# A change to a kernel

A Trainium2 kernel in Tile. Each change is traced through the code before it is run; then its result is given, and at the end why.

## The inputs

From the reference program:

~~~python
D_MODEL = 1024
BATCH = 1
SEQ = 2048
DEPTH = 1
DEC_BATCH = 8
DEC_SEQ = 16
PAST_LEN = 128
CHUNK = 64
GDN_HEADS = 4
GDN_HEAD_DIM = 128
GDN_WIDTH = GDN_HEADS * GDN_HEAD_DIM
SC_WIDTH = D_MODEL - GDN_WIDTH
GDN_CONV = 4
SC_CONV = 3
D_FF = -(-8 * D_MODEL // (3 * 256)) * 256
EPS = 1e-6
OFF_QKV = 3 * GDN_WIDTH
OFF_Z = OFF_QKV + GDN_WIDTH
OFF_B = OFF_Z + GDN_HEADS
OFF_A = OFF_B + GDN_HEADS
OFF_SB = OFF_A + SC_WIDTH
OFF_SC = OFF_SB + SC_WIDTH
IN_DIM = OFF_SC + SC_WIDTH
kernel_name = 'hybrid_gdn_shortconv_stream_step'
_drawn_inputs = setup_inputs
def setup_inputs(seed: int = 0) -> dict:
    key = jax.random.key(seed)
    ks = jax.random.split(key, 24)
    f32 = jnp.float32
    def nrm(k, shape, scale):
        return jax.random.normal(k, shape, f32) * scale
    def gain(k, shape):
        return 1.0 + 0.02 * jax.random.normal(k, shape, f32)
    dt = jnp.exp(jax.random.uniform(ks[9], (DEPTH, GDN_HEADS), f32, np.log(1e-3), np.log(1e-1)))
    return {
        'x_prompt': nrm(ks[0], (BATCH, SEQ, D_MODEL), 1.0),
        'x_sample': nrm(ks[1], (DEC_BATCH, DEC_SEQ, D_MODEL), 1.0),
        'cache_gdn_conv': nrm(ks[2], (DEPTH, DEC_BATCH, GDN_CONV - 1, 3 * GDN_WIDTH), 1.0),
        'state_gdn': nrm(ks[3], (DEPTH, DEC_BATCH, GDN_HEADS, GDN_HEAD_DIM, GDN_HEAD_DIM), 0.05),
        'cache_sc_conv': nrm(ks[4], (DEPTH, DEC_BATCH, SC_CONV - 1, SC_WIDTH), 1.0),
        'norm_mix_pre': gain(ks[5], (DEPTH, D_MODEL)),
        'w_in': nrm(ks[6], (DEPTH, D_MODEL, IN_DIM), D_MODEL ** -0.5),
        'conv_qkv_w': nrm(ks[7], (DEPTH, GDN_CONV, 3 * GDN_WIDTH), GDN_CONV ** -0.5),
        'a_log': jnp.log(jax.random.uniform(ks[8], (DEPTH, GDN_HEADS), f32, 1.0, 16.0)),
        'dt_bias': dt + jnp.log(-jnp.expm1(-dt)),
        'gdn_norm_w': gain(ks[10], (DEPTH, GDN_HEAD_DIM)),
        'conv_sc_w': nrm(ks[11], (DEPTH, SC_CONV, SC_WIDTH), SC_CONV ** -0.5),
        'w_o': nrm(ks[12], (DEPTH, D_MODEL, D_MODEL), D_MODEL ** -0.5),
        'norm_mix_post': gain(ks[13], (DEPTH, D_MODEL)),
        'norm_ffn_pre': gain(ks[14], (DEPTH, D_MODEL)),
        'w_gate': nrm(ks[15], (DEPTH, D_MODEL, D_FF), D_MODEL ** -0.5),
        'w_up': nrm(ks[16], (DEPTH, D_MODEL, D_FF), D_MODEL ** -0.5),
        'w_down': nrm(ks[17], (DEPTH, D_FF, D_MODEL), D_FF ** -0.5),
        'norm_ffn_post': gain(ks[18], (DEPTH, D_MODEL)),
    }
def setup_inputs(seed=0):
    import zlib
    import numpy as np
    out = dict(_drawn_inputs(seed))
    spreads = {}
    factors = {'gdn_norm_w': 5.744, 'norm_mix_post': 3.327, 'norm_ffn_pre': 3.429, 'norm_ffn_post': 5.037}
    for name, (base, spread) in spreads.items():
        noise = np.random.default_rng([zlib.crc32(name.encode()), seed]).standard_normal(out[name].shape)
        drawn = base * np.exp(spread * noise) if base else spread * noise
        out[name] = __import__('jax').numpy.asarray(drawn.astype(out[name].dtype))
    for name, factor in factors.items():
        out[name] = (out[name] * factor).astype(out[name].dtype)
    return out
~~~

## The kernel

This version passes the check below. Parts that the changes do not touch are left out, as marked.

~~~python
from contextlib import ExitStack
import numpy as np
import concourse.bass as bass
import concourse.tile as tile
from concourse import mybir
from concourse._compat import with_exitstack
F32 = mybir.dt.float32
F32R = mybir.dt.float32r
BF16 = mybir.dt.bfloat16
AF = mybir.ActivationFunctionType
ALU = mybir.AluOpType
PSUM = bass.MemoryType.PSUM
DRAM = bass.MemoryType.DRAM
P = 128
D = 1024
KD = D // P
H = 4
DFF = 2816
NF = DFF // P
NT = 17
SAMPLE = 16
NS = 8
LS = 16
EPS = 1e-6
NEG = -1.0e30
GROUPS = [[0, 1, 16], [2, 3, 4], [5, 6, 7], [8, 9, 10], [11, 12, 13], [14, 15]]
MAXT = max(len(g) for g in GROUPS)
W1 = MAXT * P
TLS = True
O_SPLIT = 14
NPD, NPT, NPG = 3, 2, 2
NR, NKV = 3, 3
NWB = 12
NDA = 6
NDR = 4
NWE = 2
NSP = 2
NDW = 21
FGROUPS = [list(range(0, 6)), list(range(6, 12)), list(range(12, 17))]
FPLACE = {t: (gi, i) for gi, g in enumerate(FGROUPS) for i, t in enumerate(g)}
FCHUNKS = [range(0, 4), range(4, 8), range(8, 12), range(12, 16), range(16, 22)]
FCH = {f: (ch, kk) for ch, c in enumerate(FCHUNKS) for kk, f in enumerate(c)}
CONSTS = {"ident": (0, 128), "ones": (128, 256), "tri_p": (256, 384), "tri_s": (384, 512),
          "blk_s": (512, 640), "smask": (640, 648), "neg_p": (648, 776), "neg_s": (776, 904)}
NCONST = 904
def shape_constants():
    c = np.zeros((P, NCONST), np.float32)
    i = np.arange(P)
    c[:, 0:128] = np.eye(P)
    c[:, 128:256] = 1.0
    c[:, 256:384] = i[:, None] <= i[None, :]
    same = (i[:, None] // LS) == (i[None, :] // LS)
    c[:, 384:512] = same & (i[:, None] <= i[None, :])
    c[:, 512:640] = same
    c[:, 648:776] = np.where(c[:, 256:384] > 0, 0.0, NEG)
    c[:, 776:904] = np.where(c[:, 384:512] > 0, 0.0, NEG)
    c[:, 640:648] = (i[:, None] // LS) == np.arange(NS)[None, :]
    return c
# ... lines 59 to 87 left out
):
    nc = tc.nc
    V, A, G, T = nc.vector, nc.scalar, nc.gpsimd, nc.tensor
    const = ctx.enter_context(tc.tile_pool(name="const", bufs=1))
    dram = ctx.enter_context(tc.tile_pool(name="dram", bufs=1, space=DRAM))
    mixd = [dram.tile([P, KD, P], F32, name=f"mixd{t}") for t in range(NT)]
    wsplit = [dram.tile([P, 2, KD, P], F32, name=f"wsplit{j}") for j in range(28)]
    hTd = [dram.tile([P, KD, len(g) * P], F32, name=f"hTd{gi}") for gi, g in enumerate(FGROUPS)]
    partd = [[dram.tile([len(g) // 2, P, 7, len(c) // 2, P], F32, name=f"partd{gi}_{ch}") for ch, c in enumerate(FCHUNKS)]
             for gi, g in enumerate(FGROUPS)]
    lastd = [dram.tile([P, 2, len(c) // 2, P], F32, name=f"lastd{ch}") for ch, c in enumerate(FCHUNKS)]
    fsplit = [dram.tile([P, 7, 2, 512], F32, name=f"fsplit{f}") for f in range(NF)]
    x2d = [dram.tile([P, D], F32, name=f"x2d{t}") for t in range(NT)]
    cst = const.tile([P, NCONST], F32, name="cst")
    nc.scalar.dma_start(out=cst[:, 0:256], in_=consts[:, 0:256])
    late = lambda: nc.scalar.dma_start(out=cst[:, 256:], in_=consts[:, 256:])
    ident, ones, tri_p, tri_s, blk_s, smask, neg_p, neg_s = (cst[:, a:b] for a, b in CONSTS.values())
    vec = const.tile([P, 17], F32, name="vec")
# ... lines 106 to 109 left out
    neghalf = const.tile([P, 4 * MAXT], F32, name="neghalf")
    V.memset(neghalf, -0.5)
    def rstd(small, ss, n, scale, eps, tag):
        m = small.tile([P, n], F32, tag=tag + "m", name=tag + "m")
        V.tensor_scalar(out=m, in0=ss, scalar1=scale, scalar2=eps, op0=ALU.mult, op1=ALU.add)
        r = small.tile([P, n], F32, tag=tag + "r", name=tag + "r")
        G.tensor_tensor(out=r, in0=m, in1=neghalf[:, :n], op=ALU.pow)
        return r
    def mm3(ps, pairs):
        n = len(pairs)
        for i, (l, r) in enumerate(pairs):
            T.matmul(ps, l, r, start=(i == 0), stop=(i == n - 1))
    ps_o = ExitStack()
    ps_p = ctx.enter_context(ExitStack())
    with ExitStack() as ph:
        psd = ps_p.enter_context(tc.tile_pool(name="psd", bufs=NPD, space=PSUM))
        pst = ps_p.enter_context(tc.tile_pool(name="pst", bufs=NPT, space=PSUM))
        gp = ph.enter_context(tc.tile_pool(name="gdn", bufs=1))
        wk = ph.enter_context(tc.tile_pool(name="wk", bufs=1))
        small = ph.enter_context(tc.tile_pool(name="small", bufs=2))
        def obank():
            return pso.tile([P, 512], F32, tag="o", name="obank")
        def tbank():
            return pst.tile([P, 512], F32, tag="t", name="tbank")
        def bank():
            return psg.tile([P, 512], F32, tag="g", name="gbank")
        S = gp.tile([P, H, P], F32, tag="S", name="S_init", bufs=2)
        V.memset(S, 0.0)
        junk = gp.tile([P, D // 2], BF16, name="junk")
        junkv = gp.tile([P, D // 2], BF16, name="junkv")
        junkq = gp.tile([P, P], BF16, name="junkq")
        junko = gp.tile([P, P], BF16, name="junko")
        inner = ph.enter_context(ExitStack())
        psg = inner.enter_context(tc.tile_pool(name="psg", bufs=NPG, space=PSUM))
        pso = inner.enter_context(tc.tile_pool(name="pso", bufs=8 - NPD - NPT - NPG, space=PSUM))
        dp = inner.enter_context(tc.tile_pool(name="dp", bufs=1))
        hp = inner.enter_context(tc.tile_pool(name="hp", bufs=KD + 3))
        wp = inner.enter_context(tc.tile_pool(name="wp", bufs=2))
        cp = inner.enter_context(tc.tile_pool(name="cp", bufs=2))
        def spread(r, n):
            c = n * P
            rg = small.tile([P, W1], F32, tag="rg", name="rg", bufs=1)
            V.tensor_mul(rg[:, :c].rearrange("p (t i) -> p t i", t=n), ident.unsqueeze(1).broadcast_to([P, n, P]),
                         r.unsqueeze(2).broadcast_to([P, n, P]))
            ps = tbank()
            T.matmul(ps[:, :c], ones, rg[:, :c], start=True, stop=True)
            rb = small.tile([P, W1], F32, tag="rb", name="rb", bufs=1)
            A.copy(rb[:, :c], ps[:, :c])
            return rb
        def x_prep(tiles):
            n = len(tiles)
            c = n * P
            ss = small.tile([P, MAXT], F32, tag="xss", name="xss")
            s2 = small.tile([P, MAXT], F32, tag="xs2", name="xs2")
            for i, t in enumerate(tiles):
                for q in range(2):
                    xt = cp.tile([P, D // 2], F32, tag="x", name="xt")
# ... lines 167 to 176 left out
            for k in range(KD):
                xk = cp.tile([P, W1], F32, tag="xk", name="xk", bufs=3)
# ... lines 179 to 181 left out
                h = hp.tile([P, W1], F32R, tag="hi", name="hi")
                l = hp.tile([P, W1], F32R, tag="lo", name="lo")
# ... lines 184 to 189 left out
        def x_first(tiles):
# ... lines 191 to 194 left out
            for k in range(KD):
                raw = ubuf[k] if k < len(ubuf) else gp.tile([P, H, P], F32, tag="dt", name="dt", bufs=2 * MAXT)
# ... lines 197 to 199 left out
                xk = cp.tile([P, W1], F32, tag="xk", name="xk", bufs=3)
# ... lines 201 to 212 left out
            for k in range(KD):
                raw = raws[k]
                V.tensor_mul(raw, raw, rb[:, :c])
                l = hp.tile([P, W1], F32R, tag="lo", name="lo")
                h = hp.tile([P, W1], F32R, tag="hi", name="hi")
# ... lines 218 to 223 left out
        def gate_prep(tiles, hi, lo):
# ... lines 225 to 228 left out
            mm3(ps[:16, :c], [(wba[:, k, :], v[k][:, :c]) for k in range(KD) for v in (hi, lo)])
            bsb = small.tile([16, W1], F32, tag="bsb", name="bsb", bufs=1)
            A.activation(bsb[:, :c], ps[:16, :c], AF.Identity, scale=gsct[:, 0:1], bias=gbia[:, 0:1])
            ps = tbank()
            for i in range(n):
                T.transpose(ps[:, i * 16:(i + 1) * 16], bsb[:, i * P:(i + 1) * P], ident[:16, :16])
            def sm(nm, w=4 * MAXT):
                return small.tile([P, w], F32, tag=nm, name=nm)
            m = n * 8
            yv, mx, ab, e, u, l, cr, ru, sp = (sm(nm, 8 * MAXT) for nm in
                                               ("yv", "mx", "ab", "ee", "uu", "ll", "cr", "ru", "sp"))
            ps3 = ps[:, :16 * n].rearrange("p (t c) -> p t c", c=16)
            y3 = yv[:, :m].rearrange("p (t c) -> p t c", c=8)
            V.tensor_copy(y3, ps3[:, :, 0:8])
            V.tensor_add(y3, y3, ps3[:, :, 8:16])
            V.tensor_scalar_max(mx[:, :m], yv[:, :m], 0.0)
            V.scalar_tensor_tensor(ab[:, :m], yv[:, :m], -1.0, yv[:, :m], op0=ALU.mult, op1=ALU.max)
            A.activation(e[:, :m], ab[:, :m], AF.Exp, scale=-1.0)
            V.tensor_scalar_add(u[:, :m], e[:, :m], 1.0)
# ... lines 248 to 282 left out
            rw = small.tile([4 * MAXT, P], F32, tag="rw", name="rw", bufs=1)
            V.tensor_scalar_mul(rw[:m], ps[:m, :P], -1.0)
            grow = dram.tile([4 * MAXT, P], F32, name=f"grow{tiles[0]}")
            nc.scalar.dma_start(out=grow[:m], in_=rw[:m])
            dts = []
            for i, t in enumerate(tiles):
                dt = gp.tile([P, H, P], F32, tag="dt", name="dt", bufs=2 * MAXT)
# ... lines 290 to 297 left out
        def weights(j, gi):
            w2 = wp.tile([P, 2, KD, P], F32R, tag="w2", name="w2", bufs=3)
# ... lines 300 to 304 left out
            for q in range(2):
                c = slice(4 * q, 4 * q + 4)
                wr = wp.tile([P, KD // 2, P], F32, tag="wr", name="wr", bufs=3)
# ... lines 308 to 315 left out
        def project(j, hi, lo, c):
            jj, wh, wl = pending.pop(0)
            assert jj == j
            ps = psd.tile([P, 512], F32, tag="d", name="dbank")
            pairs = []
            for k in range(KD):
                pairs += [(wh[:, k, :], hi[k][:, :c]), (wh[:, k, :], lo[k][:, :c]), (wl[:, k, :], hi[k][:, :c])]
            mm3(ps[:, :c], pairs)
            fetch()
            return ps
        order = [(j, gi) for gi in range(len(GROUPS)) for j in range(28)]
        pending = []
        def fetch():
            if order:
                j, gi = order.pop(0)
                pending.append((j, *weights(j, gi)))
        def taps(acc, raw, w, n, cols):
            for d in range(n - 1):
                V.scalar_tensor_tensor(acc, raw(d), w[:, d:d + 1], acc, op0=ALU.mult, op1=ALU.add)
        def conv_qkv(tiles, ci, ps, dst):
# ... lines 336 to 340 left out
            acc = cp.tile([P, W1], F32, tag="acc", name="acc", bufs=3)
            if npr:
                R = cp.tile([P, 3 + W1], F32, tag="R", name="R", bufs=NR)
# ... lines 344 to 348 left out
            if npr < n:
                Rs = cp.tile([P, NS, 3 + LS], F32, tag="Rs", name="Rs")
# ... lines 351 to 356 left out
        def sumsq(ps, n, nm):
            ss = small.tile([P, n], F32, tag=nm, name=nm)
            for i in range(n):
                A.activation(junkq, ps[:, i * P:(i + 1) * P], AF.Square, accum_out=ss[:, i:i + 1])
            return ss
        def qkv_stage(tiles, hi, lo, gt, pool):
            n = len(tiles)
            c = n * P
            kt = pool.tile([P, H, MAXT, P], F32, tag="kt", name="kt")
            vt = pool.tile([P, H, MAXT, P], F32, tag="vt", name="vt")
            kT, qT, ssq = [], [], []
            sb = gt["sb"].rearrange("p (t h) -> p t h", h=H)
            for h in range(H):
                raw = cp.tile([P, W1], F32, tag="kvT", name="kraw", bufs=NKV)
# ... lines 371 to 382 left out
                o = pool.tile([P, W1], F32, tag="kT", name="kT", bufs=H)
                A.copy(o[:, :c], ps[:, :c])
                kT.append(o)
            for h in range(H):
                raw = cp.tile([P, W1], F32, tag="kvT", name="vraw", bufs=NKV)
# ... lines 388 to 393 left out
            for h in range(H):
                o = pool.tile([P, W1], F32, tag="qT", name="qT", bufs=H)
# ... lines 396 to 402 left out
        def z_stage(tiles, hi, lo, gt):
            c = len(tiles) * P
            sz = gp.tile([P, H, W1], F32, tag="sz", name="sz")
            for h in range(H):
                ps = project(12 + h, hi, lo, c)
                A.activation(sz[:, h, :c], ps[:, :c], AF.Silu)
            gt["sz"] = sz
        def sc_stage(tiles, hi, lo):
# ... lines 411 to 414 left out
            for b in range(4):
                w = scw[:, b, :]
                pC = project(16 + 3 * b, hi, lo, c)
                cs = cp.tile([P, W1], F32, tag="cs", name="cs")
                A.copy(cs[:, :c], pC[:, :c])
                pH = project(17 + 3 * b, hi, lo, c)
                acc = cp.tile([P, W1], F32, tag="acc", name="acc", bufs=3)
                if npr:
                    u = cp.tile([P, 3 + W1], F32, tag="R", name="u", bufs=NR)
# ... lines 424 to 428 left out
                if npr < n:
                    us = cp.tile([P, NS, 3 + LS], F32, tag="Rs", name="us")
# ... lines 431 to 437 left out
                yo = cp.tile([P, W1], F32, tag="cs", name="yo")
# ... lines 439 to 441 left out
        def pair_stage(tiles, gi, gt):
            n = len(tiles)
            sa = dram.tile([MAXT, 4, H, 32, 32], F32, name=f"sa{gi}")
            sT = dram.tile([MAXT, 4, H, 32, 32], F32, name=f"sT{gi}")
            sU = dram.tile([MAXT, 4, H, 32, 32], F32, name=f"sU{gi}")
            gt["AU"], gt["QK"] = [], gt["dt"]
            for i in range(n):
# ... lines 449 to 454 left out
                au = gp.tile([P, H, P], F32, tag="AU", name="AU", bufs=MAXT)
# ... lines 456 to 462 left out
            As = wk.tile([P, NS * (P + LS)], F32, tag="As", name="As")[:, :1024].rearrange("p (j i) -> p j i", j=32)
            Ts = wk.tile([P, NS * (P + LS)], F32, tag="Ts", name="Ts")[:, :1024].rearrange("p (j i) -> p j i", j=32)
            nc.sync.dma_start(out=As[:m], in_=sa[:n].rearrange("t b h j i -> (t b h) j i"))
            V.memset(Ts[:m], 0.0)
            V.memset(Ts[:m].rearrange("p i j -> p (i j)")[:, 0:1024:33], 1.0)
            for j in range(31):
                pr = wk.tile([P, 256], F32, tag="pr", name="pr")
# ... lines 470 to 478 left out
        def level_stage(tiles, gt):
            gt["U"] = []
            for i, t in enumerate(tiles):
                s = t == SAMPLE
                U = ubuf[MAXT] if s else ubuf[i]
# ... lines 484 to 493 left out
                xs = wk.tile([P, H, 64], F32, tag="xs", name="xs")
# ... lines 495 to 516 left out
                xs = wk.tile([P, H, 64], F32, tag="xs", name="xs")
# ... lines 518 to 522 left out
        h4 = lambda a: a.rearrange("p (h d) -> p h d", h=H)
        def bc(a):
            return a.unsqueeze(2).broadcast_to([P, H, P])
        def out_stage(t, i, o, gt):
            sso = small.tile([P, H], F32, tag="sso", name="sso")
            for h in range(H):
                A.activation(junko, o[:, h, :], AF.Square, accum_out=sso[:, h:h + 1])
            e = small.tile([P, H], F32, tag="sqe", name="sqe")
            for h in range(H):
                V.tensor_scalar(out=e[:, h:h + 1], in0=gt["ssq"][h][:, i:i + 1], scalar1=EPS, scalar2=P * P * EPS,
                                op0=ALU.add, op1=ALU.mult)
            V.tensor_add(e, e, sso)
            f = rstd(small, e, H, 1.0 / P, 0.0, "of")
            V.tensor_mul(o, o, bc(f))
            ps = obank()
            for h in range(H):
                T.transpose(ps[:, h * P:(h + 1) * P], o[:, h, :], ident)
            ot = wk.tile([P, H, P], F32, tag="ot", name="ot")
            V.scalar_tensor_tensor(ot, h4(ps), g_hd, gt["sz"][:, :, i * P:(i + 1) * P], op0=ALU.mult, op1=ALU.mult)
            nc.scalar.dma_start(out=mixd[t][:, 0:4, :], in_=ot)
        def chunk_stage(t, i, gt, S):
# ... lines 544 to 548 left out
            r = wk.tile([P, H, P], F32, tag="r", name="r")
# ... lines 550 to 552 left out
            U = gt["U"][i]
            for h in range(H):
                T.matmul(ps[:, h * P:(h + 1) * P], U[:, h, :], r[:, h, :], start=True, stop=True)
            yt = wk.tile([P, H, P], F32, tag="yt", name="yt")
            A.copy(yt, h4(ps))
            kl = wk.tile([P, H, P], F32, tag="kl", name="kl")
# ... lines 559 to 562 left out
            Sn = gp.tile([P, H, P], F32, tag="S", name="S", bufs=2)
# ... lines 564 to 569 left out
            o = wk.tile([P, H, P], F32, tag="o", name="o")
# ... lines 571 to 577 left out
        def sample_stage(t, i, gt):
            c0, c1 = i * P, (i + 1) * P
            kz = wk.tile([P, NS * (P + LS)], F32, tag="As", name="kz").rearrange("p (s x) -> p s x", s=NS)
            qz = wk.tile([P, NS * (P + LS)], F32, tag="Ts", name="qz").rearrange("p (s x) -> p s x", s=NS)
            G.memset(kz, 0.0)
            G.memset(qz, 0.0)
            kl = wk.tile([P, H, P], F32, tag="kl", name="kls")
            G.tensor_tensor(out=kl, in0=gt["kt"][:, :, i, :], in1=bc(gt["tl"][:, 4 * i:4 * i + 4]), op=ALU.mult)
            neG = small.tile([P, H], F32, tag="neG", name="neG")
            V.tensor_scalar_mul(neG, gt["eG"][:, 4 * i:4 * i + 4], -1.0)
            r = wk.tile([P, H, P], F32, tag="r", name="rs")
            yt = wk.tile([P, H, P], F32, tag="yt", name="yts")
            o = wk.tile([P, H, P], F32, tag="o", name="os")
            for h in range(H):
                st = wk.tile([P, NS, P], F32, tag="st", name="st", bufs=2)
                tc.keep_in_program_order(nc.sync.dma_start(out=st, in_=state[:, h].rearrange("s k v -> k s v")))
                G.tensor_copy(kz[:, :, 0:LS], gt["kT"][h][:, c0:c1].rearrange("p (s l) -> p s l", s=NS))
                G.tensor_copy(qz[:, :, 0:LS], gt["qT"][h][:, c0:c1].rearrange("p (s l) -> p s l", s=NS))
                kf, qf = kz.rearrange("p s x -> p (s x)"), qz.rearrange("p s x -> p (s x)")
                psk, psq = bank(), bank()
                for s in range(NS):
                    T.matmul(psk[:, :P], kf[:, s * P:(s + 1) * P], st[:, s, :], start=(s == 0), stop=(s == NS - 1))
                for s in range(NS):
                    T.matmul(psq[:, :P], qf[:, s * P:(s + 1) * P], st[:, s, :], start=(s == 0), stop=(s == NS - 1))
                V.scalar_tensor_tensor(r[:, h, :], psk[:, :P], neG[:, h:h + 1], gt["vt"][:, h, i, :],
                                       op0=ALU.mult, op1=ALU.add)
                V.tensor_scalar_mul(o[:, h, :], psq[:, :P], gt["eG"][:, 4 * i + h:4 * i + h + 1])
                ps = bank()
                T.matmul(ps[:, :P], gt["U"][i][:, h, :], r[:, h, :], start=True, stop=True)
                A.copy(yt[:, h, :], ps[:, :P])
                ps = bank()
                T.matmul(ps[:, :P], gt["QK"][i][:, h, :], yt[:, h, :], start=True, stop=True)
                V.tensor_add(o[:, h, :], o[:, h, :], ps[:, :P])
                for q in range(2):
                    ye = wk.tile([P, 4, P], F32, tag="ye", name="ye")
                    V.tensor_mul(ye, yt[:, h, :].unsqueeze(1).broadcast_to([P, 4, P]), bc(smask[:, 4 * q:4 * q + 4]))
                    ps = bank()
                    T.matmul(ps, kl[:, h, :], ye.rearrange("p s v -> p (s v)"), start=True, stop=True)
                    sq = st[:, 4 * q:4 * q + 4, :]
                    V.tensor_mul(sq, sq, bc(gt["eLs"][:, NS * h + 4 * q:NS * h + 4 * q + 4]))
                    V.tensor_add(sq, sq, h4(ps))
                nc.scalar.dma_start(out=state_s[:, h].rearrange("s k v -> k s v"), in_=st)
            out_stage(t, i, o, gt)
        ubuf = [gp.tile([P, H, P], F32, name=f"ubuf{i}") for i in range(MAXT + 1)]
        hi, lo = x_first(GROUPS[0])
        fetch()
        late()
        cw = gp.tile([P, 12, 4], F32, name="cw")
        scw = gp.tile([P, 4, 3], F32, name="scw")
        nc.scalar.dma_start(out=cw, in_=conv_w)
        nc.scalar.dma_start(out=scw, in_=sc_w)
        cch = gp.tile([P, 12, NS, 3], F32, name="cch")
        sch = gp.tile([P, 4, NS, 2], F32, name="sch")
        nc.scalar.dma_start(out=cch, in_=cache_c)
        nc.scalar.dma_start(out=sch, in_=cache_s)
        hist = gp.tile([P, 12, 3], F32, name="hist")
        shist = gp.tile([P, 4, 2], F32, name="shist")
        G.memset(hist, 0.0)
        G.memset(shist, 0.0)
        al = gp.tile([P, 4], F32, name="al")
        nega = gp.tile([P, 4], F32, name="nega")
# ... lines 639 to 641 left out
        gsct = gp.tile([16, 1], F32, name="gsct")
        nc.scalar.dma_start(out=gsct, in_=gsc)
        gbia = gp.tile([16, 1], F32, name="gbia")
        V.memset(gbia, 0.0)
        nc.scalar.dma_start(out=gbia[4:8, :], in_=gates[1].unsqueeze(1))
        wba_r = gp.tile([P, KD, 8], F32, name="wba_r")
        nc.scalar.dma_start(out=wba_r, in_=w_ba)
        wba = gp.tile([P, KD, 16], F32R, name="wba")
        A.copy(wba[:, :, 0:8], wba_r)
        V.tensor_sub(wba[:, :, 8:16], wba_r, wba[:, :, 0:8].bitcast(F32))
        for u in ubuf:
            G.memset(u, 0.0)
        for gi, tiles in enumerate(GROUPS):
# ... lines 655 to 661 left out
            for i, t in enumerate(tiles):
                if t == SAMPLE:
                    sample_stage(t, i, gt)
                else:
                    S = chunk_stage(t, i, gt, S)
# ... lines 667 to 674 left out
        op = ps_o.enter_context(tc.tile_pool(name="op", bufs=1, reuse_waits="tile", side="right"))
        pft = ps_p.enter_context(tc.tile_pool(name="pft", bufs=3, space=PSUM, reuse_waits="tile"))
        gpost = op.tile([P, D], F32, name="gpost")
        nc.sync.dma_start(out=gpost, in_=rows_[0].partition_broadcast(P))
        ojunk = op.tile([P, 512], BF16, name="ojunk")
        woh, wol = [], []
        for k in range(KD):
            wr = op.tile([P, D], F32, tag="xo", name="wor", bufs=2)
            nc.sync.dma_start(out=wr, in_=w_o[k])
            wh = op.tile([P, D], F32R, name=f"woh{k}")
            wl = op.tile([P, D], F32R, name=f"wol{k}")
# ... lines 686 to 689 left out
        def o_tile(t):
            mr = op.tile([P, KD, P], F32, tag="mr", name="mr")
            nc.sync.dma_start(out=mr, in_=mixd[t])
            xt = op.tile([P, D], F32, tag="xo", name="xo", bufs=2)
            nc.sync.dma_start(out=xt, in_=x[t])
            pss = [psd.tile([P, 512], F32, tag="d", name="dbank"), tbank()]
            for kh in range(2):
                mh = op.tile([P, KD // 2, P], F32R, tag="mh", name="mh", bufs=3)
                ml = op.tile([P, KD // 2, P], F32R, tag="ml", name="ml", bufs=3)
# ... lines 699 to 707 left out
            ss = op.tile([P, 4], F32, tag="oss", name="oss", bufs=2)
# ... lines 709 to 721 left out
            hx = op.tile([P, D], F32, tag="hx", name="hx")
            V.tensor_scalar_mul(hx, xt, r)
            ht = op.tile([P, KD, P], F32, tag="ht", name="ht")
            for n in range(2):
                ps = pft.tile([P, 512], F32, tag="t", name="ftbank")
# ... lines 727 to 736 left out
    def fbank():
        i = nbank[0] % 8
        nbank[0] += 1
        pool, tag = (psd, "d") if i < NPD else (pst, "t") if i < NPD + NPT else (pft, "t")
        return pool.tile([P, 512], F32, tag=tag, name="fbank")
    dring, dprep, cast = {}, [], []
    def down_chunk(ch):
        c = len(FCHUNKS[ch]) // 2
        def load(q):
            r = []
            for f in (FCHUNKS[ch][2 * q], FCHUNKS[ch][2 * q + 1]):
                t = dr.tile([P, D], F32, tag="dr", name="dr", bufs=4)
                nc.sync.dma_start(out=t, in_=w_dn[f])
                r += [t[:, :512], t[:, 512:]]
            return r
        def part(i, q):
# ... lines 753 to 764 left out
            w = pool.tile([P, 2, 512], F32R, tag="dw", name="dw", bufs=b)
# ... lines 766 to 771 left out
        for lo in range(0, c, 2):
# ... lines 773 to 780 left out
    def prep_step(n):
        for _ in range(n):
            if dprep:
                try:
                    next(dprep[0])
                except StopIteration:
                    dprep.pop(0)
    dorder = range(len(FCHUNKS))
    late = ctx.enter_context(ExitStack())
    KH = KD // 2
    PARTS = ("B11", "T3", "T1", "T2", "B21", "T4", "B22")
    HW = max(len(g) for g in FGROUPS) * P // 2
    with ExitStack() as ph:
        fp = ph.enter_context(tc.tile_pool(name="fp", bufs=1, reuse_waits="tile"))
        def ffn_load(gi, fs):
            hw = len(FGROUPS[gi]) * P // 2
            for k in range(KD):
                h = fs.tile([P, 2 * HW], F32, tag="h", name="fh", bufs=KD)
                nc.sync.dma_start(out=h[:, :2 * hw], in_=hTd[gi][:, k, :])
                yield h
        def blocks(gi, hs, k):
            hw = len(FGROUPS[gi]) * P // 2
            return hs[k][:, :hw], hs[k][:, hw:2 * hw], hs[KH + k][:, :hw], hs[KH + k][:, hw:2 * hw]
        def ffn_sums(gi, hs, fs):
            hw = len(FGROUPS[gi]) * P // 2
            t3 = []
            for k in range(KH):
                b11, b12, b21, b22 = blocks(gi, hs, k)
                t3.append(fs.tile([P, HW], F32, tag="t3", name="ft3", bufs=KH)[:, :hw])
                V.tensor_sub(t3[k], b22, b12)
                V.tensor_sub(b12, b12, b11)
            return t3
        def ffn_prep(gi, hs, t3, X, names):
            hw = len(FGROUPS[gi]) * P // 2
            for nm in names:
                X[nm] = ([], [])
                for k in range(KH):
# ... lines 818 to 823 left out
                    if gi == 1 and nm == "B11":
                        h = fd.tile([P, HW], F32R, tag="xh", name="xh", bufs=KH)
                        l = fe.tile([P, 512], F32R, tag="s" + "ABCD"[k], name="xl")
                    else:
                        h = fp.tile([P, HW], F32R, tag=f"xh{nm}{k}", name="xh")
                        l = fp.tile([P, HW], F32R, tag=f"xl{nm}{k}", name="xl")
# ... lines 830 to 835 left out
        FIRST, REST = PARTS[:4], PARTS[4:]
        with tc.tile_pool(name="fs", bufs=1, reuse_waits="tile") as fs:
            hs = list(ffn_load(0, fs))
            hid = ffn_prep(0, hs, ffn_sums(0, hs, fs), {}, PARTS)
        fe = ph.enter_context(tc.tile_pool(name="fe", bufs=1, reuse_waits="tile"))
        nw, early, wl = [0], [], []
        def wpair():
            if early:
                return op.tile([P, 2, 512], F32R, tag=early.pop(0), name="fw")
            pool, b = (fe, NWE) if nw[0] % NWB < NWE else (fb, NWB - NWE)
            nw[0] += 1
            return pool.tile([P, 2, 512], F32R, tag="w", name="fw", bufs=b)
        def gu_weights(gi, f):
            rg = fe.tile([P, D], F32, tag="rg", name="rg", bufs=2)
            ru = fe.tile([P, D], F32, tag="ru", name="ru", bufs=2)
# ... lines 851 to 858 left out
            else:
                nc.sync.dma_start(out=rg, in_=w_gu[f, 0].rearrange("p k c -> p (k c)"))
                wl[:] = [nc.sync.dma_start(out=ru, in_=w_gu[f, 1].rearrange("p k c -> p (k c)"))]
                s = [fe.tile([P, 512], F32, tag=nm, name=nm) for nm in ("sA", "sB", "sC", "sD")]
# ... lines 863 to 878 left out
        def ffetch(n=7):
            if n == 7 and not forder:
                return
            if not fpend or len(fpend[-1][2]) == 7:
                gi, f = forder.pop(0)
                fpend.append((gi, f, [], gu_weights(gi, f)))
            for _ in range(n):
                fpend[-1][2].append(next(fpend[-1][3]))
        def product(ps, w, b, first):
            wh, wl = w
            bh, bl = b
            hw = ps.shape[-1]
            for k in range(KH):
                c = slice(k * P, (k + 1) * P)
                for ci, (w_, b_) in enumerate(((wh, bh), (wh, bl), (wl, bh))):
                    T.matmul(ps, w_[:, c], b_[k][:, :hw], start=(first and k == 0 and ci == 0),
                             stop=(k == KH - 1 and ci == 2), skip_group_check=not first)
        def gu_start(gi, f, X):
            hw = len(FGROUPS[gi]) * P // 2
            g_, f_, W, _ = fpend[0]
            assert (g_, f_) == (gi, f)
            banks = [fbank()[:, :hw] for _ in range(4)]
            for b, w, nm in zip(banks, W, ("B11", "T3", "T1", "T2")):
                product(b, w, X[nm], True)
            return banks
# ... lines 904 to 911 left out
        fb = ph.enter_context(tc.tile_pool(name="fb", bufs=1, reuse_waits="tile"))
        side = ExitStack()
        fd = side.enter_context(tc.tile_pool(name="fd", bufs=1, reuse_waits="tile", side="right"))
        ffetch(5 - NWE)
        def gate_up(gi, f, X, banks):
# ... lines 917 to 919 left out
            def ct(nm):
                return fb.tile([P, HW], F32, tag=nm, name=nm)[:, :hw]
# ... lines 922 to 948 left out
            if kk % 2 == 0:
                a11 = fb.tile([P, HW], F32, tag="a11", name="a11", bufs=2)
                a21 = fb.tile([P, HW], F32, tag="a21", name="a21", bufs=2)
                held[gi] = a11, a21
                v1, v2 = a11[:, :hw], a21[:, :hw]
            else:
                a11, a21 = held[gi]
                pt = fb.tile([P, 6, HW], F32, tag="pt", name="pt")
# ... lines 957 to 977 left out
        for gi in range(len(FGROUPS)):
# ... lines 979 to 983 left out
            for f in range(NF):
# ... lines 985 to 994 left out
                elif f == 10:
                    side.close()
                    dr = late.enter_context(tc.tile_pool(name="dr", bufs=1, reuse_waits="tile", side="right"))
                    c = len(FCHUNKS[0]) // 2
                    a = dr.tile([P, 2, c * P], F32, name="ar0")
                    nc.sync.dma_start(out=a, in_=partd[0][0][0, :, 0:2].rearrange("p i q c -> p i (q c)"))
                    first_parts = [dr.tile([P, 2, c * P], F32R, name=f"as0{i}") for i in range(2)]
# ... lines 1002 to 1008 left out
    with ExitStack() as ph:
        dn = ph.enter_context(tc.tile_pool(name="dn", bufs=1, reuse_waits="tile"))
        MC = max(len(c) for c in FCHUNKS)
        def acc_add(dst, ps, eng=V):
            if eng is V:
                V.tensor_add(dst, dst, ps)
            else:
                G.tensor_tensor(out=dst, in0=dst, in1=ps, op=ALU.add)
        def rows(u):
            gi, j = u
            g, hw = FGROUPS[gi][0] * P, len(FGROUPS[gi]) * P // 2
            n = P if j < len(FGROUPS[gi]) // 2 else 64
            return [(g + j * P, n), (g + hw + j * P, n)]
        yr = y.rearrange("t p d -> (t p) d")
        def load_x2(xt, p0, r0, n):
            while n:
                t, o = divmod(r0, P)
                m = min(n, P - o)
                nc.sync.dma_start(out=xt[p0:p0 + m], in_=x2d[t][o:o + m])
                p0, r0, n = p0 + m, r0 + m, n - m
        def split(v, e, first=False):
            n = v.shape[-1]
            a = dn.tile([P, 2, MC * P // 2], F32R, tag="as", name="as", bufs=NDA)
            ins = A.copy(a[:, 0, :n], v)
            if first:
                cast[:] = [ins]
            e.tensor_tensor(out=a[:, 1, :n], in0=v, in1=a[:, 0, :n].bitcast(F32), op=ALU.subtract)
            return a
        def load_parts(src, lo, hi):
            n = src.shape[-2] * P
            a = dn.tile([P, 4, MC * P // 2], F32, tag="ar", name="ar", bufs=3)
            nc.sync.dma_start(out=a[:, :hi - lo, :n], in_=src[:, lo:hi].rearrange("p i q c -> p i (q c)"))
            return [a[:, i, :n] for i in range(hi - lo)]
        def product(ps, ch, a, i, start):
            c = len(FCHUNKS[ch]) // 2
            while (ch, i, c - 1) not in dring:
                prep_step(1)
            for q in range(c):
                w = dring[ch, i, q]
                for ci, (x_, y_) in enumerate(((0, 0), (0, 1), (1, 0))):
                    T.matmul(ps, a[:, x_, q * P:(q + 1) * P], w[:, y_], start=(start and q == 0 and ci == 0),
                             stop=(q == c - 1 and ci == 2), skip_group_check=True)
        def finish(v, places):
            xt = dr.tile([P, D], F32, tag="dr", name="xr", bufs=4)
            for p0, (r0, n) in places:
                load_x2(xt, p0, r0, n)
            ss = dn.tile([P, 2], F32, tag="ss2", name="fss2", bufs=2)
# ... lines 1056 to 1065 left out
        def evac(dst, ps, ch):
            if ch == 0:
                A.copy(dst, ps)
            else:
                acc_add(dst, ps)
        def down_pair(ch, u, last):
# ... lines 1072 to 1077 left out
            if u not in acc:
                acc[u] = dn.tile([P, 4, 512], F32, name=f"acc{gi}_{j}")
# ... lines 1080 to 1097 left out
        def down_single(ch, u):
            src = lastd[ch]
            a1, a2 = load_parts(src, 0, 2)
            if u not in acc:
                acc[u] = dn.tile([P, 2, 512], F32, name="accs")
# ... lines 1103 to 1118 left out
        for ch, chunk in enumerate(FCHUNKS):
            end = ch == len(FCHUNKS) - 1
            if ch == 1:
                gpo = dn.tile([P, D], F32, name="gpo")
                nc.sync.dma_start(out=gpo, in_=rows_[1].partition_broadcast(P))
                junk = dn.tile([P, 512], BF16, name="junkd")
# ... lines 1125 to 1133 left out
def pack(i):
# ... lines 1135 to 1157 left out
    a["vecs"] = np.concatenate([f["norm_mix_pre"][0].reshape(KD, P).T, f["norm_ffn_pre"][0].reshape(KD, P).T,
                                f["gdn_norm_w"][0].reshape(1, P).T], axis=1)
    a["rows"] = np.concatenate([f["norm_mix_post"], f["norm_ffn_post"]])
    a["gates"] = np.concatenate([f["a_log"], f["dt_bias"]])
    a["gsc"] = np.array(([-1.0] * 4 + [1.0] * 4) * 2, np.float32).reshape(16, 1)
    a["consts"] = shape_constants()
    return {k: np.ascontiguousarray(v) for k, v in a.items()}
_OUTS = [("y", (NT, P, D)), ("conv_p", (P, 12, 3)), ("sc_p", (P, 4, 2)), ("state_p", (P, H, P)),
         ("conv_s", (P, 12, NS, 3)), ("sc_s", (P, 4, NS, 2)), ("state_s", (NS, H, P, P))]
def kernel(**inputs):
# ... lines 1168 to 1171 left out
    for name, a in pack(inputs).items():
        arrays[f"in_{name}"] = a
        args.append(nc.dram_tensor(f"in_{name}", a.shape, mybir.dt.from_np(a.dtype), kind="ExternalInput").ap())
    for name, shape in _OUTS:
        args.append(nc.dram_tensor(f"out_{name}", shape, F32, kind="ExternalOutput").ap())
# ... lines 1177 to 1191 left out
~~~

## The check

Each version is built for the chip and then run in the instruction-level simulator with its race detector on. The run must end, and the outputs must be finite and agree with the reference within bounds. A version can fail by a data race, a semaphore race, a deadlock, NaN or inf, wrong values, a read of memory that it has not written, or a refusal by the build. The simulator fills memory that was never written with NaN and refuses most reads of bytes that still belong to an earlier tile. Tile gives a tile its slot at its first write; tiles of one tag take their slots in the order in which the code first writes them, while other ready work may be reordered; a deadlock over slots is found when the kernel is built.

## Change 1, to the kernel above

~~~diff
--- before.py
+++ after.py
@@ -41,8 +41,9 @@
 FCHUNKS = [range(0, 4), range(4, 8), range(8, 12), range(12, 16), range(16, 22)]
 FCH = {f: (ch, kk) for ch, c in enumerate(FCHUNKS) for kk, f in enumerate(c)}
 CONSTS = {"ident": (0, 128), "ones": (128, 256), "tri_p": (256, 384), "tri_s": (384, 512),
-          "blk_s": (512, 640), "smask": (640, 648), "neg_p": (648, 776), "neg_s": (776, 904)}
-NCONST = 904
+          "blk_s": (512, 640), "smask": (640, 648), "neg_p": (648, 776), "neg_s": (776, 904),
+          "pick": (904, 912), "half": (912, 914)}
+NCONST = 914
 def shape_constants():
     c = np.zeros((P, NCONST), np.float32)
     i = np.arange(P)
@@ -54,6 +55,8 @@
     c[:, 512:640] = same
     c[:, 648:776] = np.where(c[:, 256:384] > 0, 0.0, NEG)
     c[:, 776:904] = np.where(c[:, 384:512] > 0, 0.0, NEG)
+    c[:, 904:912] = (i[:, None] % 32 < 8) & (i[:, None] % 8 == np.arange(8)[None, :])
+    c[:, 912:914] = (i[:, None] // LS) % 2 == np.arange(2)[None, :]
     c[:, 640:648] = (i[:, None] // LS) == np.arange(NS)[None, :]
     return c
 @with_exitstack
@@ -101,7 +104,7 @@
     cst = const.tile([P, NCONST], F32, name="cst")
     nc.scalar.dma_start(out=cst[:, 0:256], in_=consts[:, 0:256])
     late = lambda: nc.scalar.dma_start(out=cst[:, 256:], in_=consts[:, 256:])
-    ident, ones, tri_p, tri_s, blk_s, smask, neg_p, neg_s = (cst[:, a:b] for a, b in CONSTS.values())
+    ident, ones, tri_p, tri_s, blk_s, smask, neg_p, neg_s, pick, half = (cst[:, a:b] for a, b in CONSTS.values())
     vec = const.tile([P, 17], F32, name="vec")
     nc.scalar.dma_start(out=vec, in_=vecs)
     g_pre = vec[:, 0:8]
@@ -226,21 +229,21 @@
             npr = sum(t != SAMPLE for t in tiles)
             c = n * P
             ps = tbank()
-            mm3(ps[:16, :c], [(wba[:, k, :], v[k][:, :c]) for k in range(KD) for v in (hi, lo)])
-            bsb = small.tile([16, W1], F32, tag="bsb", name="bsb", bufs=1)
-            A.activation(bsb[:, :c], ps[:16, :c], AF.Identity, scale=gsct[:, 0:1], bias=gbia[:, 0:1])
+            for k in range(KD):
+                for q, v in enumerate((hi, lo)):
+                    r = slice(32 * (2 * (k % 2) + q), 32 * (2 * (k % 2) + q) + 32)
+                    T.matmul(ps[r, :c], wba[:, k, :], v[k][:, :c].bitcast(F32), start=(k < 2), stop=(k >= KD - 2))
+            bsb = small.tile([P, W1], F32, tag="bsb", name="bsb", bufs=1)
+            A.activation(bsb[:, :c], ps[:, :c], AF.Identity, scale=gsct[:, 0:1], bias=gbia[:, 0:1])
             ps = tbank()
             for i in range(n):
-                T.transpose(ps[:, i * 16:(i + 1) * 16], bsb[:, i * P:(i + 1) * P], ident[:16, :16])
+                T.matmul(ps[:, i * 8:(i + 1) * 8], bsb[:, i * P:(i + 1) * P], pick, start=True, stop=True)
             def sm(nm, w=4 * MAXT):
                 return small.tile([P, w], F32, tag=nm, name=nm)
             m = n * 8
             yv, mx, ab, e, u, l, cr, ru, sp = (sm(nm, 8 * MAXT) for nm in
                                                ("yv", "mx", "ab", "ee", "uu", "ll", "cr", "ru", "sp"))
-            ps3 = ps[:, :16 * n].rearrange("p (t c) -> p t c", c=16)
-            y3 = yv[:, :m].rearrange("p (t c) -> p t c", c=8)
-            V.tensor_copy(y3, ps3[:, :, 0:8])
-            V.tensor_add(y3, y3, ps3[:, :, 8:16])
+            V.tensor_copy(yv[:, :m], ps[:, :m])
             V.tensor_scalar_max(mx[:, :m], yv[:, :m], 0.0)
             V.scalar_tensor_tensor(ab[:, :m], yv[:, :m], -1.0, yv[:, :m], op0=ALU.mult, op1=ALU.max)
             A.activation(e[:, :m], ab[:, :m], AF.Exp, scale=-1.0)
@@ -460,8 +463,8 @@
                     r = slice(32 * b, 32 * b + 32)
                     nc.sync.dma_start(out=sa[i, b].rearrange("h j i -> j h i"), in_=au[r, :, r])
             m = n * 16
-            As = wk.tile([P, NS * (P + LS)], F32, tag="As", name="As")[:, :1024].rearrange("p (j i) -> p j i", j=32)
-            Ts = wk.tile([P, NS * (P + LS)], F32, tag="Ts", name="Ts")[:, :1024].rearrange("p (j i) -> p j i", j=32)
+            As = wk.tile([P, 1024], F32, tag="As", name="As").rearrange("p (j i) -> p j i", j=32)
+            Ts = wk.tile([P, 1024], F32, tag="Ts", name="Ts").rearrange("p (j i) -> p j i", j=32)
             nc.sync.dma_start(out=As[:m], in_=sa[:n].rearrange("t b h j i -> (t b h) j i"))
             V.memset(Ts[:m], 0.0)
             V.memset(Ts[:m].rearrange("p i j -> p (i j)")[:, 0:1024:33], 1.0)
@@ -577,10 +580,11 @@
             return Sn
         def sample_stage(t, i, gt):
             c0, c1 = i * P, (i + 1) * P
-            kz = wk.tile([P, NS * (P + LS)], F32, tag="As", name="kz").rearrange("p (s x) -> p s x", s=NS)
-            qz = wk.tile([P, NS * (P + LS)], F32, tag="Ts", name="qz").rearrange("p (s x) -> p s x", s=NS)
-            G.memset(kz, 0.0)
-            G.memset(qz, 0.0)
+            kf = wk.tile([P, NS * 32], F32, tag="kz", name="kz")
+            qf = wk.tile([P, NS * 32], F32, tag="qz", name="qz")
+            kz, qz = (a.rearrange("p (s x) -> p s x", s=NS) for a in (kf, qf))
+            G.memset(kf, 0.0)
+            G.memset(qf, 0.0)
             kl = wk.tile([P, H, P], F32, tag="kl", name="kls")
             G.tensor_tensor(out=kl, in0=gt["kt"][:, :, i, :], in1=bc(gt["tl"][:, 4 * i:4 * i + 4]), op=ALU.mult)
             neG = small.tile([P, H], F32, tag="neG", name="neG")
@@ -593,12 +597,12 @@
                 tc.keep_in_program_order(nc.sync.dma_start(out=st, in_=state[:, h].rearrange("s k v -> k s v")))
                 G.tensor_copy(kz[:, :, 0:LS], gt["kT"][h][:, c0:c1].rearrange("p (s l) -> p s l", s=NS))
                 G.tensor_copy(qz[:, :, 0:LS], gt["qT"][h][:, c0:c1].rearrange("p (s l) -> p s l", s=NS))
-                kf, qf = kz.rearrange("p s x -> p (s x)"), qz.rearrange("p s x -> p (s x)")
                 psk, psq = bank(), bank()
-                for s in range(NS):
-                    T.matmul(psk[:, :P], kf[:, s * P:(s + 1) * P], st[:, s, :], start=(s == 0), stop=(s == NS - 1))
-                for s in range(NS):
-                    T.matmul(psq[:, :P], qf[:, s * P:(s + 1) * P], st[:, s, :], start=(s == 0), stop=(s == NS - 1))
+                for ps, f in ((psk, kf), (psq, qf)):
+                    for e in range(2):
+                        for s in range(e, NS, 2):
+                            rows = slice(16 * (s - e), 16 * (s - e) + 32)
+                            T.matmul(ps[rows, :P], f[:, 32 * s - 16 * e:32 * s - 16 * e + 32], st[:, s, :], start=not e, stop=bool(e))
                 V.scalar_tensor_tensor(r[:, h, :], psk[:, :P], neG[:, h:h + 1], gt["vt"][:, h, i, :],
                                        op0=ALU.mult, op1=ALU.add)
                 V.tensor_scalar_mul(o[:, h, :], psq[:, :P], gt["eG"][:, 4 * i + h:4 * i + h + 1])
@@ -608,14 +612,14 @@
                 ps = bank()
                 T.matmul(ps[:, :P], gt["QK"][i][:, h, :], yt[:, h, :], start=True, stop=True)
                 V.tensor_add(o[:, h, :], o[:, h, :], ps[:, :P])
-                for q in range(2):
-                    ye = wk.tile([P, 4, P], F32, tag="ye", name="ye")
-                    V.tensor_mul(ye, yt[:, h, :].unsqueeze(1).broadcast_to([P, 4, P]), bc(smask[:, 4 * q:4 * q + 4]))
+                ye = wk.tile([P, 2, P], F32, tag="ye", name="ye")
+                V.tensor_mul(ye, yt[:, h, :].unsqueeze(1).broadcast_to([P, 2, P]), half.unsqueeze(2).broadcast_to([P, 2, P]))
+                V.tensor_mul(st, st, gt["eLs"][:, NS * h:NS * h + NS].unsqueeze(2).broadcast_to([P, NS, P]))
+                for g in range(4):
+                    rows = slice(32 * g, 32 * g + 32)
                     ps = bank()
-                    T.matmul(ps, kl[:, h, :], ye.rearrange("p s v -> p (s v)"), start=True, stop=True)
-                    sq = st[:, 4 * q:4 * q + 4, :]
-                    V.tensor_mul(sq, sq, bc(gt["eLs"][:, NS * h + 4 * q:NS * h + 4 * q + 4]))
-                    V.tensor_add(sq, sq, h4(ps))
+                    T.matmul(ps[:, :2 * P], kl[rows, h, :], ye[rows].rearrange("p s v -> p (s v)"), start=True, stop=True)
+                    V.tensor_add(st[:, 2 * g:2 * g + 2], st[:, 2 * g:2 * g + 2], ps[:, :2 * P].rearrange("p (s v) -> p s v", s=2))
                 nc.scalar.dma_start(out=state_s[:, h].rearrange("s k v -> k s v"), in_=st)
             out_stage(t, i, o, gt)
         ubuf = [gp.tile([P, H, P], F32, name=f"ubuf{i}") for i in range(MAXT + 1)]
@@ -639,16 +643,16 @@
         nc.scalar.dma_start(out=al, in_=gates[0].partition_broadcast(P))
         A.activation(nega, al, AF.Exp)
         V.tensor_scalar_mul(nega, nega, -1.0)
-        gsct = gp.tile([16, 1], F32, name="gsct")
+        gsct = gp.tile([P, 1], F32, name="gsct")
         nc.scalar.dma_start(out=gsct, in_=gsc)
-        gbia = gp.tile([16, 1], F32, name="gbia")
+        gbia = gp.tile([P, 1], F32, name="gbia")
         V.memset(gbia, 0.0)
         nc.scalar.dma_start(out=gbia[4:8, :], in_=gates[1].unsqueeze(1))
         wba_r = gp.tile([P, KD, 8], F32, name="wba_r")
         nc.scalar.dma_start(out=wba_r, in_=w_ba)
-        wba = gp.tile([P, KD, 16], F32R, name="wba")
+        wba = gp.tile([P, KD, 32], F32, name="wba")
+        V.memset(wba, 0.0)
         A.copy(wba[:, :, 0:8], wba_r)
-        V.tensor_sub(wba[:, :, 8:16], wba_r, wba[:, :, 0:8].bitcast(F32))
         for u in ubuf:
             G.memset(u, 0.0)
         for gi, tiles in enumerate(GROUPS):
@@ -1159,7 +1163,7 @@
                                 f["gdn_norm_w"][0].reshape(1, P).T], axis=1)
     a["rows"] = np.concatenate([f["norm_mix_post"], f["norm_ffn_post"]])
     a["gates"] = np.concatenate([f["a_log"], f["dt_bias"]])
-    a["gsc"] = np.array(([-1.0] * 4 + [1.0] * 4) * 2, np.float32).reshape(16, 1)
+    a["gsc"] = np.array(([-1.0] * 4 + [1.0] * 4) * 16, np.float32).reshape(P, 1)
     a["consts"] = shape_constants()
     return {k: np.ascontiguousarray(v) for k, v in a.items()}
 _OUTS = [("y", (NT, P, D)), ("conv_p", (P, 12, 3)), ("sc_p", (P, 4, 2)), ("state_p", (P, H, P)),
~~~

### Trace

1. Hunks in order.
- Constants: `pick` (columns 904:912) and `half` (912:914) are added, `NCONST = 914`; both arrive with the `late` DMA of `cst[:, 256:]`.
- `gate_prep`: 16 fp32 matmuls into four 32-partition slices of one `tbank()`; `bsb` becomes [128, W1]; the transposes become matmuls with `pick`; one copy into `yv`.
- `pair_stage`: tags `As`, `Ts` shrink to 1024 columns.
- `sample_stage`: new tags `kz`, `qz`, [128, 256], zeroed on GpSimd.
- `psk`, `psq`: 32-partition outputs, two matmuls per slice.
- State update: `ye` [128, 2, 128], `st` scaled once, four K=32 matmuls, each in its own `bank()`.
- `gsct`, `gbia` become [128, 1]; `wba` becomes F32 [128, 8, 32], zeroed, columns 0:8 copied.
- `pack`: `gsc` becomes 128 rows.

2. Constants. `late()` is called before the group loop, so the write of `pick` and `half` precedes their readers in the trace. `pick[i, j]` is 1 for i in {j, 32+j, 64+j, 96+j}. `half[i, e]` is 1 where sequence `i // 16` has parity e. The unpacking lists ten names for ten entries.

3. Gate matmuls, by hand. Slice index is `2 * (k % 2) + q`.
- k=0: hi to partitions 0:32, lo to 32:64, `start=True`.
- k=1: hi to 64:96, lo to 96:128, `start=True`.
- k=2, 4: 0:32 and 32:64; k=3, 5: 64:96 and 96:128; no flags.
- k=6, 7: the same slices with `stop=True`.
Does a later `start` clear an open group's bits? The Trainium skill, page "PSUM — Partial Sum Buffer", states that a first matmul clears the bits of its bank only on the quadrants it writes, and that groups in different quadrants of one bank are independent. M is 32 here, so each start touches one quadrant and each quadrant gets exactly one start. All have K=128 from partition 0, so these are column tiles, which the same page allows to share a bank. c is 384 or 256, inside 512 columns.

4. Operands of those matmuls. `wba[:, k, :]` is F32 [128, 32], `v[k][:, :c].bitcast(F32)` is F32: both SBUF, same dtype. `hi + lo` reconstructs the input, and `wba` now holds the full fp32 weight, so dropping the low-weight half loses nothing. `V.memset(wba, 0.0)` covers all bytes before `A.copy(wba[:, :, 0:8], wba_r)`; Tile orders the two writes. Output rows 8:32 of each quadrant are written zeros. Whether plain fp32 matmuls at output partition 96 are accepted: the printed lines break no stated rule, and the start partitions 0/32/64/96 are the legal column positions.

5. Activation over 128 partitions. All of `ps[:, :384]` was written in step 3. `gsct` row p is -1 for p%8 < 4 and +1 otherwise, so rows 32b+j carry the same sign as row j. `gbia` is zero except rows 4:8, so `dt_bias` is counted once, in quadrant 0. The `pick` matmul gives `out[token, j] = sum of bsb[32b+j, token]` over b = 0..3: scale times the full sum plus the bias. Output is [128, 8] at columns 0:8, 8:16, 16:24, each a single start/stop matmul; a later start clears bits, not data. `m = n * 8` = 24 matches, and the layout (t, 8) equals the old `y3`. The rest of `gate_prep` is left out.

6. `As`/`Ts`. The old views already used `[:, :1024]`; the shape seen by the loop is unchanged. `kz`, `qz` no longer share those tags, so the slot waits on the release of `As`, `Ts` vanish; no data passed through them.

7. Space per partition. `As`, `Ts`: 4608 to 4096 bytes each, -1024. `kz`, `qz`: +2048. `ye`: 2048 to 1024, -1024. `wba`: 512 to 1024, +512. `cst`: +40. `bsb`, `gsct`, `gbia` keep their bytes per partition. Net about +550 bytes; the total cannot be formed from the printed lines.

8. `kf` layout. Sequence s sits at columns 32s..32s+16, zeros at 32s+16..32s+32, from `G.memset(kf, 0.0)`; the per-head copy overwrites only `[:, :, 0:LS]`. Both run on GpSimd over the same partitions per core.
- e=0, s=0: rows 0:32, columns 0:32: sequence 0, then zeros. s=6: rows 96:128, columns 192:224.
- e=1, s=1: rows 0:32, columns 16:48: zeros of block 0, then sequence 1 (32:48), landing on rows 16:32. s=3: rows 32:64, columns 80:112. s=7: rows 96:128, columns 208:240, below 256.
Token rows 16s..16s+16 thus receive `k_s . st[:, s, :]`, as before. Four starts open four quadrants, then four accumulations close them; the quadrant rule of step 3 keeps them apart. All 128 rows of `psk[:, :P]` are written before VectorE reads them.

9. PSUM slots of tag `g`, NPG = 2. `psk`, `psq` take both. The `U` bank needs `psk` released, which follows the `r` instruction; the `QK` bank needs `psq` or the `U` bank released, after `tensor_scalar_mul(o...)` or `A.copy(yt...)`. Banks g=0..3 alternate; each is released by its own `tensor_add`. No release depends on a later tile, so no cycle forms.

10. State scaling. `V.tensor_mul(st, st, ...)` overwrites `st`, read by 16 matmuls traced earlier; Tile tracks that write-after-read. The scale `eLs[:, 8h:8h+8]` joins the two old slices of four. Both SBUF inputs start at partition 0.

11. State update. For g: `kl[rows, h, :]` is [32, 128], `ye[rows]` is [32, 256], both from partition 32g; output [128, 256]. Rows 32g..32g+16 are sequence 2g (parity 0), the next 16 are sequence 2g+1, so column block e holds the update of sequence 2g+e. g=0 adds into `st[:, 0:2]`, g=3 into `st[:, 6:8]`. Do different row tiles collide in a bank? The PSUM page warns that row tiles of one tiling mode must not write one bank and quadrant at once. `ps = bank()` stands inside the loop: g=0 and g=1 are in different live tiles, and g=2 reuses a slot only after the VectorE add of g=0, which waited for its matmul. Neighbours: the `QK` matmul before g=0 holds the other slot, and the next head's `psk` waits for the release of g=2's bank. The Trainium skill, page "TensorE: Matmul & The Clock Gate", lists row position 96 as legal for operands starting there.

12. The store of `st` follows all four adds by tracked dependency. `ye` is written whole each head; `smask` is no longer read here.

13. Weighing. Values, flags and slots close in steps 3 to 12. The remaining risk is a refusal: four groups open in one PSUM tile without `skip_group_check`, tiled fp32 matmuls at partition 96, or 550 more bytes; none is shown by a printed line. The riskiest new access is the row-tiled write of step 11, closed by `ps = bank()` inside `for g in range(4)`. The version is expected to pass.

Verdict before the run: it passes the check (chance of passing: 72 in 100).

### Result

The version passed the check.

## Why change 1 passed

A near version failed with a data race:

~~~text
PsumBankConflict: PSUM bank conflict (core 0): PE WRITE(gbank_1809) and the earlier PE WRITE(gbank_1809) both use PSUM bank 6, partitions 0-31, and nothing orders them: the earlier instruction is PE instruction #926 and engine PE is only synchronized with PE instructions through #916. PSUM collision: two Tensor Engine matmuls from different row tiles (stationary operands at SBUF partitions 0 and 32, tiling mode 32x128) write the same PSUM bank quadrant (partitions 0-127 and 0-127) without ordering. The PE array runs different row tiles of one tiling mode concurrently; on trn2 this is NRT error 1004 (PSUM_COLLISION) at 4 or more fp32 columns per matmul and silently wrong sums at 1-2 columns.
[cut]
~~~

From that version to this one:

~~~diff
--- before.py
+++ after.py
@@ -615,13 +615,10 @@
                 ye = wk.tile([P, 2, P], F32, tag="ye", name="ye")
                 V.tensor_mul(ye, yt[:, h, :].unsqueeze(1).broadcast_to([P, 2, P]), half.unsqueeze(2).broadcast_to([P, 2, P]))
-                for q in range(2):
+                V.tensor_mul(st, st, gt["eLs"][:, NS * h:NS * h + NS].unsqueeze(2).broadcast_to([P, NS, P]))
+                for g in range(4):
+                    rows = slice(32 * g, 32 * g + 32)
                     ps = bank()
-                    for g in (2 * q, 2 * q + 1):
-                        rows = slice(32 * g, 32 * g + 32)
-                        T.matmul(ps[:, 256 * (g % 2):256 * (g % 2) + 256], kl[rows, h, :], ye[rows].rearrange("p s v -> p (s v)"),
-                                 start=True, stop=True)
-                    sq = st[:, 4 * q:4 * q + 4, :]
-                    V.tensor_mul(sq, sq, bc(gt["eLs"][:, NS * h + 4 * q:NS * h + 4 * q + 4]))
-                    V.tensor_add(sq, sq, h4(ps))
+                    T.matmul(ps[:, :2 * P], kl[rows, h, :], ye[rows].rearrange("p s v -> p (s v)"), start=True, stop=True)
+                    V.tensor_add(st[:, 2 * g:2 * g + 2], st[:, 2 * g:2 * g + 2], ps[:, :2 * P].rearrange("p (s v) -> p s v", s=2))
                 nc.scalar.dma_start(out=state_s[:, h].rearrange("s k v -> k s v"), in_=st)
             out_stage(t, i, o, gt)
~~~

The riskiest place is the new state update in `sample_stage`. Its four K=32 matmuls take `kl[rows, h, :]` and `ye[rows]` from partitions 0, 32, 64 and 96, so they are four row tiles, each writing all 128 output partitions.

The deciding rule is in the Trainium skill, page "PSUM — Partial Sum Buffer": different row tiles of one tiling mode must not write one bank and quadrant at the same time, even at different addresses. The message agrees.

The near version called `ps = bank()` once per `q` and put `g in (2 * q, 2 * q + 1)` into columns 0:256 and 256:512 of that tile. For q=0 the stationary operands start at partitions 0 and 32, the pair the message names, both writing `gbank_1809` in bank 6 with nothing but queue order between them.

Here `ps = bank()` stands inside `for g in range(4)`. With `NPG` = 2, consecutive g land in different banks, and g=2 gets g=0's slot only after `V.tensor_add(st[:, 2 * g:2 * g + 2], ...)` has read it, which waits for g=0's matmul to complete.

The original kernel wrote each such bank with one K=128 matmul, so no second row tile existed. This version on a chip: not run.

The trace in hindsight. Step 11 decided it: it raised the row-tile collision and closed it with `ps = bank()` inside `for g in range(4)`. The pass settles the doubts of steps 4, 7 and 13 for the build and simulator: four groups open in one PSUM tile without `skip_group_check`, fp32 matmuls writing from partition 96, and the 552 added bytes. On a chip these are not run. Step 4 took `hi + lo` as reconstructing the input from left-out lines of `x_prep` and `x_first`. Step 5 relied on the left-out rest of `gate_prep` using what is formed from `yv` as before.

To carry over. When a K=128 matmul is split into K=32 row tiles that write the same partition quadrant, check that each row tile gets its own PSUM tile or that a wait or an explicit drain orders them, since disjoint columns of one bank quadrant still collide. Also check that a reused slot is written only after the earlier matmul has completed, here through the reader that releases it.
